# A change to a kernel

A Trainium2 kernel in raw Bass. Each change is traced through the code before it is run; then its result is given, and at the end why.

## The inputs

From the reference program:

~~~python
D_MODEL = 1024
BATCH = 1
SEQ = 256
DEPTH = 2
N_MEM = 256
HEAD_DIM = 64
MIX_WIDTH = D_MODEL
MEM_HEADS = 4
MEM_WIDTH = MEM_HEADS * HEAD_DIM
MAIN_WIDTH = MIX_WIDTH - MEM_WIDTH
SB_HEADS = MAIN_WIDTH // HEAD_DIM
CONV_WIDTH = 3
D_FF = -(-8 * D_MODEL // (3 * 256)) * 256
N_A_LAYERS = DEPTH // 2
N_B_LAYERS = DEPTH - N_A_LAYERS
BLOCK_Q = 128
EPS = 1e-6
CHUNK = 64
N_META = 16
Q_BLOCK = 128
N_MIXERS = 3
NEG_INF = -1e30
REL_BUCKETS = 32
REL_MAX_DIST = 128
REL_HEADS = 16
D_FF_2 = 2816
A_HEADS = 8
A_HD = 64
A_VD = 2 * A_HD
B_HEADS = 16
B_Q_RANK = 256
B_KV_RANK = 256
B_VD = 64
IDX_HEADS = 8
IDX_DIM = 64
TOPK_MAX = 256
C_Q_HEADS = 16
C_KV_HEADS = 2
C_GROUP = C_Q_HEADS // C_KV_HEADS
C_HD = 64
WINDOW = 128
WINDOW_CHUNKS = -(-WINDOW // CHUNK)
C_BEHIND = WINDOW_CHUNKS * CHUNK
_drawn_inputs = setup_inputs
def setup_inputs(seed=0):
    out = dict(first_inputs(seed))
    for name, value in second_inputs(seed + 1).items():
        if name != "x":
            out[name + "_2"] = value
    return out
def setup_inputs(seed=0):
    import zlib
    import numpy as np
    out = dict(_drawn_inputs(seed))
    spreads = {}
    factors = {'kv_norm': 2.742, 'mem_norm': 5.979, 'b_q_norm_2': 8.0}
    for name, (base, spread) in spreads.items():
        noise = np.random.default_rng([zlib.crc32(name.encode()), seed]).standard_normal(out[name].shape)
        drawn = base * np.exp(spread * noise) if base else spread * noise
        out[name] = __import__('jax').numpy.asarray(drawn.astype(out[name].dtype))
    for name, factor in factors.items():
        out[name] = (out[name] * factor).astype(out[name].dtype)
    return out
~~~

## The kernel

This version passes the check below. Parts that the changes do not touch are left out, as marked.

~~~python
from contextlib import ExitStack
import numpy as np
import concourse.bass as bass
from concourse import mybir
F32 = mybir.dt.float32
F32R = mybir.dt.float32r
ACT = mybir.ActivationFunctionType
ALU = mybir.AluOpType
AX = mybir.AxisListType
P = 128
D = 1024
KT = D // P
SEQ = 256
# ... lines 14 to 17 left out
F = 2816
FT = F // P
# ... lines 20 to 22 left out
MEM = 256
EPS = 1e-6
HEADS = 16
# ... lines 26 to 28 left out
SLOT = 3 * KT * P
# ... lines 30 to 33 left out
LOG = KEYS_A + TOK + META
# ... lines 35 to 47 left out
        self.name, self.count, self.dmas, self.size, self.first = name, count, dmas, size, None
class Chunks:
    def __init__(self, stages):
        self.stages, self.at, self.landed = stages, [], []
        total = [0, 0]
        for st in stages:
# ... lines 54 to 73 left out
def two_blocks(nc, A, out):
    st, chunks = plan()
# ... lines 76 to 78 left out
    def sem(name):
        return ctx.enter_context(nc.semaphore(name))
    with ctx:
        x = sb("x", [P, KT, TOK])
        xg, y = sb("xg", [P, 2, KT, TOK], F32R), sb("y", [P, 2, KT, TOK], F32R)
        raw = [sb(f"raw{s}", [P, SLOT]) for s in range(2)]
        w_hi = [sb(f"w_hi{s}", [P, SLOT], F32R) for s in range(2)]
        w_lo = [sb(f"w_lo{s}", [P, SLOT], F32R) for s in range(2)]
        rstd, lnv, ssq, sq = sb("rstd", [P, TOK]), sb("lnv", [P, TOK]), sb("ssq", [P, TOK]), sb("sq", [P, 2, TOK])
        ident, ones, halves, tri = (sb(n, [P, P]) for n in ("ident", "ones", "halves", "tri"))
# ... lines 89 to 92 left out
        with ExitStack() as one:
# ... lines 94 to 101 left out
            with ExitStack() as ph:
                qkv = sb("qkv", [P, 2, 3, SEQ], F32, ph)
                cu, cy = sb("cu", [P, 2, SEQ + 2], F32, ph), sb("cy", [P, 2, SEQ], F32, ph)
                vn, pm, ptm = sb("vn", [P, 2, P], F32, ph), sb("pm", [P, 4, MEM], F32, ph), sb("ptm", [P, 2, 2 * SEQ], F32, ph)
                nm1, sm1, rs1 = (sb(n, [P, 4], F32, ph) for n in ("nm1", "sm1", "rs1"))
                zm, sl, spl = (sb(n, [P, 2, 384], F32, ph) for n in ("zm", "sl", "spl"))
# ... lines 108 to 110 left out
        bias = sb("bias", [P, HEADS, LOG])
# ... lines 112 to 139 left out
        ot = bias[:, 0:5, :].rearrange("p h c -> p (h c)")[:, 0:2 * D].rearrange("p (t n) -> p t n", n=D)
        gated_sq, gated_ssq = gu1[:, 0], gu1[:, 1, 0, :]
        meta_sq, meta_ssq = gu1[:, 1, 1, 0:KT * META], gu1[:, 1, 1, KT * META:KT * META + META]
        final_rstd, input_ssq = sq[:, 0, :], sq[:, 1, :]
        bank = ctx.enter_context(nc.psum_tensor("bank", [P, 8, 512], F32))
        scratch = nc.dram_tensor("bias_rows", [HEADS, SPAN], F32, kind="Internal").ap()
        skewed = nc.dram_tensor("bias_copies", [P, HEADS, SPAN], F32, kind="Internal").ap()
        landed = [sem(f"landed{s}") for s in range(2)]
# ... lines 148 to 153 stand in the diff
        x_in, meta_in, vec_first, vec_in = (sem(n) for n in ("x_in", "meta_in", "vec_first", "vec_in"))
        mem_in = [sem(f"mem_in{half}") for half in range(2)]
        rb_in, rows_built, rows_stored, rows_copied = (sem(n) for n in ("rb_in", "rows_built", "rows_stored", "rows_copied"))
        uv_in, bias_cleared, bias_in, bias_ready = sem("uv_in"), sem("bias_cleared"), sem("bias_in"), sem("bias_ready")
        ident_ready, consts, causal_ready = sem("ident_ready"), sem("consts"), sem("causal_ready")
        vecs_turned, gains_ready, meta_turned = sem("vecs_turned"), sem("gains_ready"), sem("meta_turned")
        turned, meta_hi, input_ready = sem("turned"), sem("meta_hi"), sem("input_ready")
        lam_dots, lam_exp = sem("lam_dots"), sem("lam_exp")
        sq_ready, ssq_ready, xg_hi_ready, xg_ready = sem("sq_ready"), sem("ssq_ready"), sem("xg_hi_ready"), sem("xg_ready")
        stats_done, ln_done, rstd_ready = sem("stats_done"), sem("ln_done"), sem("rstd_ready")
        gate_ready, silu_ready = sem("gate_ready"), sem("silu_ready")
        act_full, act_hi_ready, act_ready = sem("act_full"), sem("act_hi_ready"), sem("act_ready")
        y_full, y_hi_ready, y_ready = sem("y_full"), sem("y_hi_ready"), sem("y_ready")
        v_turned, v_ready, o_done = sem("v_turned"), sem("v_ready"), sem("o_done")
        m_scores, m_max, m_exp, m_probs = sem("m_scores"), sem("m_max"), sem("m_exp"), sem("m_probs")
        m_turned, m_pt = sem("m_turned"), sem("m_pt")
        s_scores, s_masked, s_log, s_soft = sem("s_scores"), sem("s_masked"), sem("s_log"), sem("s_soft")
        s_tails, s_loga, s_probs = sem("s_tails"), sem("s_loga"), sem("s_probs")
        a_sq, a_sums, a_rms, a_qk, a_vt, a_v = (sem(n) for n in ("a_sq", "a_sums", "a_rms", "a_qk", "a_vt", "a_v"))
        a_logits, a_max, a_exp, a_pd, a_turned, a_pt = (sem(n) for n in ("a_logits", "a_max", "a_exp", "a_pd", "a_turned", "a_pt"))
        a_o, a_osq, a_osum, a_orms, a_oy = (sem(n) for n in ("a_o", "a_osq", "a_osum", "a_orms", "a_oy"))
        i_cqs, i_cq_sum, i_rcq, i_cq, i_cq_hi, i_cq_ready = (sem(n) for n in ("i_cqs", "i_cq_sum", "i_rcq", "i_cq", "i_cq_hi", "i_cq_ready"))
        i_sq, i_sums, i_rms, i_ckn = (sem(n) for n in ("i_sq", "i_sums", "i_rms", "i_ckn"))
        i_kid, i_kk, i_wt, i_w, i_dot, i_rel, i_score = (sem(n) for n in ("i_kid", "i_kk", "i_wt", "i_w", "i_dot", "i_rel", "i_score"))
        i_vb, i_vb_out, i_mask, i_masked = sem("i_vb"), sem("i_vb_out"), sem("i_mask"), sem("i_masked")
        b_sq, b_sums, b_rq, b_logits, b_max, b_exp = (sem(n) for n in ("b_sq", "b_sums", "b_rq", "b_logits", "b_max", "b_exp"))
        b_p, b_turned, b_pt, b_o = (sem(n) for n in ("b_p", "b_turned", "b_pt", "b_o"))
        out_turned, out_a, out_v, stored = sem("out_turned"), sem("out_a"), sem("out_v"), sem("stored")
        v_step, a_step, g_step = sem("v_step"), sem("a_step"), sem("g_step")
# ... lines 183 to 195 left out
        def width(c):
            return c.stop - c.start
        def tile(t, d, c):
            if isinstance(d, int):
                return t[:, d, c]
            return t[:, bass.ds(d, 1), c].rearrange("p a t -> p (a t)")
        def column(t, d):
            return t[:, d:d + 1] if isinstance(d, int) else t[:, bass.ds(d, 1)]
        def across(ap, n):
            return ap.unsqueeze(1).broadcast_to([ap.shape[0], n, ap.shape[1]])
        def landed_at(stage, i, s):
            return chunks.landed[stage.first + s] + 16 * stage.dmas * i
        def place(g):
            stage, i = chunks.at[g]
            return stage, i // 2, i % 2
        def rows_of(w):
# ... lines 212 to 217 stand in the diff
            return bank[:, {0: 3, 6: 6}.get(e, 7), 0:width(prep_cols[e])]
        WIDE = (0, 1, 5)
        WIDE_SUMS = ("wo0", "down0", "wo1", "down1", "wo3", "down5")
        def is_wide(cols):
            return 2 * width(cols) <= 512
        class FeedForward:
            def __init__(self, n, cols, feeds, scale, acts, gate_up, act_cols):
                self.n, self.cols, self.feeds, self.scale = n, cols, feeds, scale
                self.prep = feeds - 1
                self.pair, (self.hi, self.lo) = acts, parts_of(acts)
                self.gate_up, self.gate, self.up, self.act_cols = gate_up, gate_up[:, 0], gate_up[:, 1], act_cols
                self.wide = is_wide(cols)
                self.smalls = FT * WIDE.index(n) if self.wide else None
                self.ups, self.downs = st[f"up{n}"], st[f"down{n}"]
                self.acts = FT * n
        one_mem = (act1, gu1, slice(0, SEQ))
        two_mem = (act2, gu2, ALL)
        last_mem = (act2, gu2, slice(0, SEQ))
# ... lines 236 to 373 left out
        def _(gp):
# ... lines 375 to 379 left out
            def split(g, a, b):
                slot, t = g % 2, slice(a, b)
                gp.wait_ge(head_ready, g + 1)
                return gp.tensor_tensor(w_lo[slot][:, t], raw[slot][:, t], w_hi[slot][:, t].bitcast(F32), ALU.subtract)
# ... lines 384 to 413 left out
            def input_sums():
                clear_ssq(5)
                settle(gp.memset(gated_ssq, 0.0))
                with gp.Fori(0, KT // 2) as i:
                    for s in range(2):
# ... lines 419 to 421 left out
                        gp.tensor_tensor(ssq[:, REAL], ssq[:, REAL], sq[:, s, REAL], ALU.add).then_inc(ssq_ready, 1)
                        gp.wait_ge(sq_ready, n + 2)
                        gp.tensor_tensor(gated_ssq, gated_ssq, gated_sq[:, s, :], ALU.add).then_inc(ssq_ready, 1)
# ... lines 425 to 429 left out
            gp.wait_ge(rest_ready, 1)
            split(1, n, 2 * n)
            gp.wait_ge(tile_rest, first_tiles(st["mem0"], 1))
            split(1, 2 * n, 3 * n).then_inc(rest_ready, 1)
# ... lines 434 to 440 left out
            def feed_forward(f):
                with gp.Fori(0, FT // 2) as i:
                    for s in range(2):
                        c = 2 * i + s
                        gate, up = f.gate[:, s, f.act_cols], f.up[:, s, f.act_cols]
                        if not f.wide:
                            gp.wait_ge(silu_ready, f.acts + c + 1)
                            gp.wait_ge(drained, f.ups.first + c + 1)
                            gp.tensor_tensor(up, gate, up, ALU.mult).then_inc(act_full, 1)
                        gp.wait_ge(act_hi_ready, f.acts + c + 1)
                        gp.tensor_tensor(tile(f.lo, c, f.act_cols), up, tile(f.hi, c, f.act_cols).bitcast(F32),
                                         ALU.subtract).then_inc(act_ready, 1)
                if f.feeds == 5:
                    gp.wait_ge(bias_in, 8 * 48)
                    settle(gp.memset(bias[0:HD, :, META + HD:KEYS_A], NEG))
                    gp.memset(bias[0:HD, :, KEYS_A + TOK - HD:KEYS_A + TOK], NEG).then_inc(bias_ready, 1)
                    input_sums()
                else:
                    sums(f.feeds)
            def split_chunks(layer):
# ... lines 461 to 467 stand in the diff
            feed_forward(ffns[0])
            gp.wait_ge(weights_used, st["mem1"].first)
            settle(gp.memset(causal[:, :], 0.0))
            gp.affine_select(out=causal[:, 0:SEQ], in_=causal[:, 0:SEQ], compare_op=ALU.is_gt, fill=NEG, base=0,
                             pattern=[[1, SEQ]], channel_multiplier=-1)
            gp.affine_select(out=causal[:, SEQ:384], in_=causal[:, SEQ:384], compare_op=ALU.is_gt, fill=NEG, base=0,
# ... lines 474 to 476 left out
            gp.memset(bias[:, :, COL_M], 0.0).then_inc(bias_cleared, 1)
# ... lines 478 to 480 left out
            gp.wait_ge(rest_ready, g)
            split(g, n, 3 * n // 2)
            gp.wait_ge(tile_rest, first_tiles(st["up2"], 2))
            split(g, 3 * n // 2, 2 * n).then_inc(rest_ready, 1)
            feed_forward(ffns[2])
            for c in range(2, 8):
                g, n = st["diff"].first + c, KT * P
                gp.wait_ge(rest_ready, g)
                split(g, n, 2 * n)
                gp.wait_ge(tile_rest, first_tiles(st["diff"], c))
                split(g, 2 * n, 3 * n).then_inc(rest_ready, 1)
            g = st["wo2"].first + 1
            gp.wait_ge(rest_ready, g)
            split(g, n, 3 * n // 2)
            gp.wait_ge(tile_rest, first_tiles(st["wo2"], 1))
            split(g, 3 * n // 2, 2 * n).then_inc(rest_ready, 1)
# ... lines 497 to 499 left out
            gp.wait_ge(weights_used, st["win"].first + 1)
            for r in range(2):
                gp.dma_start(uv[:, r, :, :], A["b_w_uv_2"][0][:, r * P:(r + 1) * P, :].rearrange("h p n -> p h n")).then_inc(uv_in, 16)
            def add_squares(c):
                gp.wait_ge(drained, st["uq"].first + c + 1)
                gp.tensor_tensor(qs[:, 0:4:2, :], qs[:, 0:4:2, :], qs[:, 1:4:2, :], ALU.add).then_inc(b_sq, 1)
            gp.wait_ge(rest_ready, st["uq"].first + 1)
            split(st["uq"].first + 1, 0, st["uq"].size).then_inc(rest_ready, 1)
            add_squares(0)
            split(st["uq"].first + 2, 0, st["uq"].size).then_inc(rest_ready, 1)
# ... lines 510 to 522 left out
        def _(act):
# ... lines 524 to 530 left out
            def split(stage, pair, s):
                g, slot = stage.first + 2 * pair + s, (stage.first + s) % 2
                act.wait_ge(landed[slot], landed_at(stage, pair, s))
                if not isinstance(g, int) or g >= 2:
                    act.wait_ge(weights_used, g - 1)
                act.activation(w_hi[slot][:, 0:stage.size], raw[slot][:, 0:stage.size], ACT.Copy).then_inc(head_ready, 1)
            def split_ahead(g):
                if g + 2 < len(chunks.at):
                    split(*place(g + 2))
# ... lines 540 to 555 left out
            def inverse_rms(e):
                c = prep_cols[e]
                act.wait_ge(stats_done, e + 1)
                act.activation(lnv[:, c], stats_bank(e), ACT.Ln, bias=eps[:, 0:1], scale=1.0 / D).then_inc(ln_done, 1)
                act.wait_ge(ln_done, e + 1)
                act.activation(rstd_m[:, c] if e == 0 else rstd[:, c], lnv[:, c], ACT.Exp, scale=-0.5).then_inc(rstd_ready, 1)
            def y_head(n, d, c, src):
                act.activation(y_hi[:, d, c], src, ACT.Copy).then_inc(y_hi_ready, 1)
            def tile_ahead(stage):
                g, (_, pair, s) = stage.first + 2, place(stage.first + 2)
                act.wait_ge(landed[g % 2], landed_at(stage, pair, s))
                act.wait_ge(weights_used, g - 3)
                act.activation(w_hi[g % 2][:, AHEAD], raw[g % 2][:, 0:KT * P], ACT.Copy).then_inc(tile_head, 1)
# ... lines 569 to 574 left out
            def split_first(g):
                act.wait_ge(landed[g], chunks.landed[g])
                for a, b, signal in ((0, 1, tile_head), (1, 3, head_ready)):
                    t = slice(a * KT * P, b * KT * P)
                    act.activation(w_hi[g][:, t], raw[g][:, t], ACT.Copy).then_inc(signal, 1)
# ... lines 580 to 587 left out
                    inverse_rms(0)
            split_first(1)
            inverse_rms(1)
            def values_turned(n):
                act.wait_ge(v_turned, n + 1)
                act.activation(vn[:, :, :], bank[:, 6, 0:2 * P].rearrange("p (a b) -> p a b", b=P), ACT.Copy).then_inc(v_ready, 1)
# ... lines 594 to 610 stand in the diff
            def pair_end(n, d):
                act.wait_ge(o_done, n + 1)
                act.activation(y_hi[:, d, REAL], bank[:, 3, 0:SEQ], ACT.Copy).then_inc(y_hi_ready, 1)
# ... lines 614 to 620 stand in the diff
                            act.activation(edots[:, :], dots[:, :], ACT.Exp).then_inc(lam_exp, 1)
                        mem_chain(2 * layer + c)
                        pair_end(attends("mem", 2 * layer + c), 6 + c)
                    elif layer:
                        stick_chain(c - 2)
                        if c == MT + 1:
                            tile_ahead(st["wo1"])
                        pair_end(attends("stick", c - 2), c - 2)
                    else:
                        act.wait_ge(y_full, c - 1)
                        act.activation(y_hi[:, c - 2, REAL], cy[:, c % 2, :], ACT.Copy).then_inc(y_hi_ready, 1)
                if not layer:
                    tile_ahead(st["wo0"])
            def diff_mixer():
                first = st["diff"].first
                def head_of_output(b):
                    act.wait_ge(a_oy, b + 1)
                    act.activation(y_hi[:, b, :], oy[:, :], ACT.Copy).then_inc(y_hi_ready, 1)
                for i in range(10):
                    h, b = i - 1, i - 2
                    if 0 <= h < 8:
                        act.wait_ge(a_sums, h + 1)
                        settle(act.activation(aln[:, :, :], bank[:, 6:8, 0:TOK], ACT.Ln, bias=eps[:, 0:1], scale=1.0 / HD))
                        act.activation(aln[:, :, :], aln[:, :, :], ACT.Exp, scale=-0.5).then_inc(a_rms, 1)
                    if b > 0:
                        head_of_output(b - 1)
                    if b >= 0:
                        act.wait_ge(a_turned, b + 1)
                        act.activation(apt[:, :], bank[:, 3, 0:384], ACT.Copy)
                        act.activation(apt0[:, :], bank[0:META, 4, 0:TOK], ACT.Copy).then_inc(a_pt, 1)
                    if i == 8:
                        g, n = first + 9, KT * P
                        act.wait_ge(landed[g % 2], chunks.landed[g])
                        act.wait_ge(weights_used, g - 1)
                        for q, signal in enumerate((tile_head, head_ready)):
                            t = slice(q * n, (q + 1) * n)
                            act.activation(w_hi[g % 2][:, t], raw[g % 2][:, t], ACT.Copy).then_inc(signal, 1)
# ... lines 658 to 660 left out
                    if 0 <= h < 8:
                        act.wait_ge(a_vt, h + 1)
                        act.activation(avn[0:META, 0, :], bank[0:META, 4, 0:P], ACT.Copy)
                        act.activation(avn[:, 1:3, :], bank[:, 4, P:3 * P].rearrange("p (a b) -> p a b", b=P), ACT.Copy).then_inc(a_v, 1)
# ... lines 665 to 711 left out
            def pick_mixer():
                index()
                first = st["uq"].first
                for i in range(11):
# ... lines 716 to 735 left out
                    if i >= 3:
                        act.wait_ge(b_o, i - 2)
                        act.activation(y_hi[:, i - 3, REAL], bank[:, 2, HD:HD + SEQ], ACT.Copy).then_inc(y_hi_ready, 1)
                    if 1 <= i < 9:
                        act.wait_ge(b_sums, i)
                        settle(act.activation(lq[:, :], bank[:, 5, 384:388], ACT.Ln, bias=eps[:, 0:1], scale=1.0 / 256))
                        act.activation(rq[:, :], lq[:, :], ACT.Exp, scale=-0.5).then_inc(b_rq, 1)
                    if i < 8:
                        act.activation(qs[:, :, :], banks, ACT.Square).then_inc(drained, 1)
# ... lines 745 to 751 left out
            def second_tile(stage):
                g, t = stage.first + 2, slice(KT * P, 2 * KT * P)
                act.wait_ge(weights_used, g - 1)
                act.activation(w_hi[g % 2][:, t], raw[g % 2][:, t], ACT.Copy).then_inc(head_ready, 1)
            def out_projection(n):
                stage, e, c, _ = outs[n]
                for i in range(4):
# ... lines 759 to 763 left out
                    act.wait_ge(drained, stage.first + i + 1)
# ... lines 765 to 769 left out
                split_ahead(stage.first + 3)
            def prepare_input(d, s):
# ... lines 772 to 775 left out
                act.activation(tile(xg_hi, d, REAL), src, ACT.Copy, scale=column(gains, G_REBASE + d)).then_inc(xg_hi_ready, 1)
            def input_rms():
                act.wait_ge(stats_done, 6)
                act.activation(lnv[:, REAL], stats_bank(5), ACT.Ln, bias=eps[:, 0:1], scale=1.0 / D).then_inc(ln_done, 1)
                act.wait_ge(ln_done, 6)
                act.activation(final_rstd[:, REAL], lnv[:, REAL], ACT.Exp, scale=-0.5).then_inc(rstd_ready, 1)
                act.wait_ge(input_ready, 1)
                act.activation(lnv[:, :], input_ssq, ACT.Ln, bias=eps[:, 0:1], scale=1.0 / D).then_inc(ln_done, 1)
                act.wait_ge(ln_done, 7)
# ... lines 785 to 790 stand in the diff
                else:
                    inverse_rms(f.prep)
                tables("silu_and_others")
                def split_halves():
                    slot, n = downs.first % 2, F // 2
                    act.wait_ge(landed[slot], landed_at(downs, 0, 0))
# ... lines 797 to 803 stand in the diff
                    gate = f.gate[:, s, f.act_cols]
# ... lines 805 to 822 stand in the diff
                    act.wait_ge(gate_ready, f.acts + c + 1)
                    gate = f.gate[:, s, f.act_cols]
                    act.activation(gate, gate, ACT.Silu).then_inc(silu_ready, 1)
                if f.wide:
                    up = wide_up
                up(0, 0)
                up(1, 1, lambda: split(ups, 1, 1))
                with act.Fori(1, FT // 2 - 1) as i:
# ... lines 831 to 839 stand in the diff
                    act.activation(meta_sq.rearrange("p (d m) -> p d m", m=META), x[:, :, 0:META], ACT.Square)
                    for d in range(KT):
                        ins = act.activation(xg_hi[:, d, 0:META], x[:, d, 0:META], ACT.Copy, scale=column(gains, G_FFN1 + d))
                    ins.then_inc(meta_hi, 1)
                def down(d, s):
                    if f.feeds < PREPS:
                        act.wait_ge(drained, downs.first + d + 1)
                    if f.feeds == 5:
                        prepare_input(d, s)
                    elif f.feeds < PREPS:
                        prepare(f.feeds, d, s, tile(x, d, f.cols))
                with act.Fori(0, KT // 2 - 1) as i:
                    for s in range(2):
                        split(downs, i + 1, s)
                        down(2 * i + s, s)
                split_ahead(downs.first + KT - 2)
                down(KT - 2, 0)
                down(KT - 1, 1)
                split_ahead(downs.first + KT - 1)
# ... lines 859 to 875 left out
            for n in range(2):
                act.wait_ge(out_turned, n + 1)
                act.activation(ot[:, 0, output_piece(n)], turned_output(n, 0), ACT.Copy).then_inc(out_a, 1)
        @block.vector
        def _(v):
# ... lines 881 to 885 left out
            def split(stage, pair, s):
                g, slot, n = stage.first + 2 * pair + s, (stage.first + s) % 2, stage.size
                v.wait_ge(head_ready, g + 1)
                v.tensor_tensor(w_lo[slot][:, 0:n], raw[slot][:, 0:n], w_hi[slot][:, 0:n].bitcast(F32), ALU.subtract).then_inc(rest_ready, 1)
            def split_ahead(g):
                if g + 2 < len(chunks.at):
                    split(*place(g + 2))
# ... lines 893 to 915 left out
            def split_first_tile(g):
                v.wait_ge(tile_head, g + 1)
                v.tensor_tensor(w_lo[g][:, first_tile], raw[g][:, first_tile], w_hi[g][:, first_tile].bitcast(F32),
                                ALU.subtract).then_inc(tile_rest, 1)
            split_first_tile(0)
            v.wait_ge(head_ready, 1)
            others = slice(KT * P, 3 * KT * P)
            v.tensor_tensor(w_lo[0][:, others], raw[0][:, others], w_hi[0][:, others].bitcast(F32), ALU.subtract).then_inc(rest_ready, 1)
# ... lines 924 to 928 left out
            def other_inputs():
# ... lines 930 to 939 left out
                v.tensor_reduce(dots[:, :], lprod[:, :, :], AX.X, ALU.add).then_inc(lam_dots, 1)
            def lambda_ends():
                v.wait_ge(lam_exp, 1)
                settle(v.tensor_tensor(lam[:, :], edots[:, 0:1], edots[:, 1:2], ALU.subtract))
                settle(v.tensor_scalar(lam[:, :], lam[:, :], 0.8 - 0.6, -1.0, ALU.add, ALU.mult))
            def take(stage, u, p, to, src, factor, scale=None):
                if p < 2:
                    v.wait_ge(parts, 2 * mixer_order(stage, u) + p + 1)
                else:
                    v.wait_ge(weights_used, stage.first + u + 1)
# ... lines 950 to 952 left out
                    ins = v.tensor_tensor(to, src, factor, ALU.mult)
                ins.then_inc(parts_read if p < 2 else drained, 1)
            def mem_chain(u, take, split_next):
                v.wait_ge(m_scores, u + 1)
                v.tensor_reduce(nm1[:, :], bank[:, 4:6, :].rearrange("p e (t m) -> p (e t) m", m=MEM), AX.X, ALU.max, negate=True).then_inc(m_max, 1)
                take(0)
# ... lines 959 to 965 stand in the diff
                take(2)
            def stick_chain(u, take):
                v.wait_ge(s_scores, u + 1)
                if u == 0:
                    v.wait_ge(causal_ready, 1)
                v.scalar_tensor_tensor(out=zm[:, :, :], in0=bank[:, 4:6, 0:384], scalar=HD ** -0.5, in1=across(causal[:, :], 2),
# ... lines 972 to 978 stand in the diff
                v.tensor_tensor(zm[:, :, :], zm[:, :, :], bank[:, 6:8, 0:384], ALU.subtract).then_inc(s_loga, 1)
                take(2)
            def pair_end(y_n, d):
                v.wait_ge(y_hi_ready, y_n + 1)
                v.tensor_tensor(y_lo[:, d, REAL], bank[:, 3, 0:SEQ], y_hi[:, d, REAL].bitcast(F32), ALU.subtract).then_inc(y_ready, 1)
            def convolve(j):
# ... lines 985 to 988 left out
                for k in (1, 2):
                    settle(v.scalar_tensor_tensor(out=cy[:, s, :], in0=cu[:, s, k:SEQ + k], scalar=taps[k], in1=cy[:, s, :],
                                                  op0=ALU.mult, op1=ALU.add))
                v.tensor_tensor(cy[:, s, :], cy[:, s, :], qkv[:, s, 0, :], ALU.mult).then_inc(y_full, 1)
            def first_mixers(layer, e):
                m, main = st[f"mem{layer}"], st["stick" if layer else "conv"]
                y0 = KT * layer
                v.wait_ge(rstd_ready, e + 1 if layer else 1)
# ... lines 997 to 1010 left out
                for c in range(2 + MT):
                    def next_part(p):
                        take_part(c + 1, p)
                    def split_next():
                        if c + 2 not in SHARED[layer]:
                            if c + 1 in SHARED[layer] or not layer and c == 0:
                                v.wait_ge(rest_ready, m.first + c + 2)
                            split_ahead(m.first + c)
# ... lines 1019 to 1152 left out
            def pick_mixer():
# ... lines 1154 to 1156 left out
                for i in range(2, 11):
# ... lines 1158 to 1182 left out
                    if b >= 0:
                        v.wait_ge(y_hi_ready, 3 * KT + b + 1)
                        v.tensor_tensor(y_lo[:, b, REAL], bank[:, 2, HD:HD + SEQ], y_hi[:, b, REAL].bitcast(F32),
                                        ALU.subtract).then_inc(y_ready, 1)
            def add_to_x(d, b, c, scale, added):
                def add(half):
                    return v.scalar_tensor_tensor(out=tile(x, d, c), in0=bank[:, b, half * width(c):(half + 1) * width(c)], scalar=scale,
                                                  in1=tile(x, d, c), op0=ALU.mult, op1=ALU.add)
                if is_wide(c):
                    add(LO).then_inc(x_half, 1)
                    v.wait_ge(x_half, added)
                return add(HI)
            def second_tile(n):
                g, t = outs[n][0].first + 2, slice(KT * P, 2 * KT * P)
                v.wait_ge(head_ready, g + 1)
                v.wait_ge(rest_ready, g)
                v.tensor_tensor(w_lo[g % 2][:, t], raw[g % 2][:, t], w_hi[g % 2][:, t].bitcast(F32), ALU.subtract).then_inc(rest_ready, 1)
            def out_projection(n):
                stage, e, c, _ = outs[n]
                for i in range(4):
                    v.wait_ge(weights_used, stage.first + i + 1)
# ... lines 1204 to 1206 left out
                    ins.then_inc(drained, 1)
                    if i == 0:
                        second_tile(n)
                    elif i < 3:
                        split_ahead(stage.first + i)
# ... lines 1212 to 1216 left out
                split_ahead(stage.first + 3)
            def input_rms():
                v.wait_ge(stats_done, 7)
                v.wait_ge(rstd_ready, 6)
                settle(v.tensor_tensor(input_ssq, stats_bank(6), final_rstd, ALU.mult))
                v.tensor_tensor(input_ssq, input_ssq, final_rstd, ALU.mult).then_inc(input_ready, 1)
                first_tile_of(st["up2"].first + 2)
            def feed_forward(f, before_last=None):
                ups, downs, e = f.ups, f.downs, f.feeds
# ... lines 1226 to 1231 stand in the diff
                if f.acts:
                    v.wait_ge(act_ready, f.acts)
                def split_halves():
                    slot, half = downs.first % 2, F // 2
                    for q, (there, count, signal) in enumerate(((half_head, f.n + 1, half_rest), (head_ready, downs.first + 1, rest_ready))):
                        t = slice(q * half, (q + 1) * half)
                        v.wait_ge(there, count)
                        v.tensor_tensor(w_lo[slot][:, t], raw[slot][:, t], w_hi[slot][:, t].bitcast(F32), ALU.subtract).then_inc(signal, 1)
                def up(c, s, first, split_next):
                    v.wait_ge(weights_used, ups.first + c + 1)
                    if not first:
# ... lines 1243 to 1256 stand in the diff
                    up = wide_up
                def split_next(s):
                    if f.prep != 6:
                        split(ups, 1, s)
                    elif s == 1:
# ... lines 1262 to 1268 stand in the diff
                                               in1=final_rstd[:, REAL], op0=ALU.mult, op1=ALU.mult)
                with v.Fori(1, FT // 2 - 1) as i:
                    for s in range(2):
                        up(2 * i + s, s, False, lambda: split(ups, i + 1, s))
                up(FT - 2, 0, False, split_halves)
                up(FT - 1, 1, False, lambda: split(downs, 0, 1))
                if e == 5:
                    v.wait_ge(meta_hi, 1)
                    for d in range(KT):
                        v.scalar_tensor_tensor(out=xg_lo[:, d, 0:META], in0=x[:, d, 0:META], scalar=column(gains, G_FFN1 + d),
                                               in1=xg_hi[:, d, 0:META].bitcast(F32), op0=ALU.mult, op1=ALU.subtract)
                    v.tensor_reduce(meta_ssq, meta_sq.rearrange("p (d m) -> p m d", m=META), AX.X, ALU.add)
                    settle(v.memset(final_rstd[:, 0:META], 1.0))
                def down(d, s, next_weights=None):
                    v.wait_ge(weights_used, downs.first + d + 1)
                    add_to_x(d, 4 + s, f.cols, f.scale, x_halves(downs) + d + 1 if f.wide else None).then_inc(drained, 1)
                    if next_weights:
                        next_weights()
                    if e < PREPS:
                        prepare(e, d, s, tile(x, d, f.cols))
                with v.Fori(0, KT // 2 - 1) as i:
                    for s in range(2):
                        down(2 * i + s, s, lambda: split(downs, i + 1, s))
                down(KT - 2, 0, lambda: split_ahead(downs.first + KT - 2))
# ... lines 1293 to 1316 left out
        def _(pe):
# ... lines 1318 to 1347 left out
            def operand(e):
                return lambda i, k: pe.wait_ge(xg_ready, xg_first[e] + k + 1)
            def stats(e):
                c = prep_cols[e]
                pe.wait_ge(ssq_ready, KT * (e + 1))
                if e:
                    pe.wait_ge(rstd_ready, e)
                mm(stats_bank(e), lhsT=ones[:, :], rhs=ssq[:, c], start=True, stop=True).then_inc(stats_done, 1)
# ... lines 1356 to 1649 left out
            def pick_steps(c):
                def logits():
# ... lines 1652 to 1657 left out
                    late = 1 if c == 7 else 0
# ... lines 1659 to 1727 left out
            def out_piece(n, i, q, order, before=None, **flags):
                stage, _, cols, _ = outs[n]
# ... lines 1730 to 1733 left out
            def early(n, p, places=range(EARLY)):
# ... lines 1735 to 1737 left out
                else:
                    pe.wait_ge(rest_ready, outs[n][0].first + i + 1)
                if n < 3 and p < 2:
                    pe.wait_ge(parts_read, 16 * (n + 1) - 1 + p)
                else:
                    pe.wait_ge(drained, outs[n][0].first)
# ... lines 1744 to 1748 left out
            def out_projection(n, *done):
                stage, _, _, order = outs[n]
                for i in range(4):
                    g = stage.first + i
                    for q in range(2):
                        if q == 1 or i != 2 or len(done) < 5:
                            pe.wait_ge(drained, max(g - 1, stage.first))
                        if i == 2 and q == 0:
                            pe.wait_ge(tile_rest, first_tiles(stage, i))
                        else:
                            pe.wait_ge(rest_ready, g + 1)
                        if 2 * i + q < len(done):
                            d = done[2 * i + q]
                            ins = out_piece(n, i, q, order[d:], y_there(n, d), start=False)
                        else:
                            ins = out_piece(n, i, q, order, y_there(n) if i == 0 else None)
# ... lines 1765 to 1775 stand in the diff
                            for i, k in enumerate(tiles):
                                if before and q == 0:
                                    before(i, k)
                                wide_head(*at, k, k == 0)
                            if q == 0 and 0 in tiles:
# ... lines 1781 to 1790 stand in the diff
                    for tiles in pieces:
# ... lines 1792 to 1805 stand in the diff
                def acts_there(i, k):
                    if f.wide and k in (0, FT - 4, FT - 2, FT - 1):
                        pe.wait_ge(act_ready, f.acts + {0: FT - 4, FT - 4: FT - 2, FT - 2: FT - 1, FT - 1: FT}[k])
                    elif not f.wide and k in (0, FT - 2):
                        pe.wait_ge(act_ready, f.acts + (FT if k else FT - 2))
                def down(d, s, before):
                    pe.wait_ge(drained, downs.first + d - 1)
                    bank_product(4 + s, (downs.first + s) % 2, 0, f.pair, f.act_cols, range(FT), before).then_inc(weights_used, 1)
                def halves_there(i, k):
                    if k == 0:
                        pe.wait_ge(half_rest, f.n + 1)
                    if k == FT // 2:
                        pe.wait_ge(rest_ready, downs.first + 1)
                    acts_there(i, k)
                down(0, 0, halves_there)
                pe.wait_ge(rest_ready, downs.first + 2)
                down(1, 1, acts_there)
                with pe.Fori(1, KT // 2 - 1) as i:
                    for s in range(2):
                        pe.wait_ge(rest_ready, downs.first + 2 * i + s + 1)
                        down(2 * i + s, s, None)
                for s in range(2):
# ... lines 1828 to 1830 left out
                    pe.wait_ge(rest_ready, downs.first + d + 1)
# ... lines 1832 to 1845 left out
            def output(n):
                for i, d in enumerate(range(KT - LAST, KT) if n else range(KT - LAST)):
                    pe.wait_ge(drained, ffns[5].downs.first + d + 1)
# ... lines 1849 to 1866 left out
~~~

## The check

Each version is built for the chip and then run in the instruction-level simulator with its race detector on. The run must end, and the outputs must be finite and agree with the reference within bounds. A version can fail by a data race, a semaphore race, a deadlock, NaN or inf, wrong values, a read of memory that it has not written, or a refusal by the build. The simulator fills memory that was never written with NaN and refuses most reads of bytes that still belong to an earlier tile. The race detector takes semaphore waits and drains, with what follows from them, as order. Queue order serves between TensorE's matmuls and transposes, except in the row-tile case below; on another engine it does not order a compute instruction's write after an earlier compute instruction's read, whatever the distance. It also counts as data races, when nothing orders them, two engines on one PSUM bank and 32-partition quadrant, reads included; two matmuls from different row tiles of one tiling mode into one bank and quadrant; and two Pool instructions in which different Q7 cores both read or both write the same 16 partitions, the cores being counted from each operand's start partition. A wait on an engine's compute instruction covers its earlier compute instructions. Most reads of SBUF or PSUM bytes last written under another tensor's name are refused, padding included.

## Change 1, to the kernel above

~~~diff
--- before.py
+++ after.py
@@ -148,6 +148,7 @@
         head_ready, rest_ready = sem("head_ready"), sem("rest_ready")
         half_head, half_rest = sem("half_head"), sem("half_rest")
         tile_head, tile_rest = sem("tile_head"), sem("tile_rest")
+        stick_head = sem("stick_head")
         weights_used, drained = sem("weights_used"), sem("drained")
         x_half, small_out = sem("x_half"), sem("small_out")
         parts, parts_read = sem("parts"), sem("parts_read")
@@ -212,6 +213,9 @@
             return w.rearrange({1: "(t p) -> t p", 2: "l (t p) -> (l t) p"}[len(w.shape)], p=P)
         def x_halves(stage):
             return KT * WIDE_SUMS.index(stage.name) if stage.name in WIDE_SUMS else None
+        def mem_exps(q):
+            return bank[:, 4 + q // 2, (q % 2) * MEM:(q % 2 + 1) * MEM]
+        soft_tail = bank[:, 4:6, 0:384]
         def input_tile(n):
             return bank[:, n // 2, (n % 2) * SEQ:(n % 2 + 1) * SEQ]
         def stats_bank(e):
@@ -461,7 +465,13 @@
                 for c in SHARED[layer]:
                     g = st[f"mem{layer}"].first + c
                     gp.wait_ge(rest_ready, g)
-                    split(g, 0, place(g)[0].size).then_inc(rest_ready, 1)
+                    if layer and c >= 4:
+                        t = slice(0, KT * P)
+                        gp.wait_ge(stick_head, c - 3)
+                        gp.tensor_tensor(w_lo[g % 2][:, t], raw[g % 2][:, t], w_hi[g % 2][:, t].bitcast(F32), ALU.subtract)
+                        split(g, KT * P, place(g)[0].size).then_inc(rest_ready, 1)
+                    else:
+                        split(g, 0, place(g)[0].size).then_inc(rest_ready, 1)
             split_chunks(0)
             sums(2)
             gp.wait_ge(rows_stored, 16)
@@ -594,17 +604,25 @@
             def mem_chain(u):
                 act.wait_ge(m_max, u + 1)
                 for q in range(4):
-                    ins = act.activation(pm[:, q, :], bank[:, 4 + q // 2, (q % 2) * MEM:(q % 2 + 1) * MEM], ACT.Exp,
-                                         bias=nm1[:, q:q + 1], accum_out=sm1[:, q:q + 1])
+                    exps = mem_exps(q)
+                    ins = act.activation(exps, exps, ACT.Exp, bias=nm1[:, q:q + 1], accum_out=sm1[:, q:q + 1])
                 ins.then_inc(m_exp, 1)
                 values_turned(attends("mem", u))
                 act.wait_ge(m_turned, u + 1)
                 act.activation(ptm[:, :, :], bank[:, 6:8, :], ACT.Copy).then_inc(m_pt, 1)
+            def split_first_tile(g):
+                act.wait_ge(landed[g % 2], chunks.landed[g])
+                act.wait_ge(weights_used, g - 1)
+                act.activation(w_hi[g % 2][:, 0:KT * P], raw[g % 2][:, 0:KT * P], ACT.Copy).then_inc(stick_head, 1)
+            def split_others(g):
+                t = slice(KT * P, place(g)[0].size)
+                act.activation(w_hi[g % 2][:, t], raw[g % 2][:, t], ACT.Copy).then_inc(head_ready, 1)
             def stick_chain(u):
                 act.wait_ge(s_masked, u + 1)
                 settle(act.activation(sl[:, :, :], zm[:, :, :], ACT.Abs))
                 settle(act.activation(sl[:, :, :], sl[:, :, :], ACT.Exp, scale=-1.0))
-                act.activation(sl[:, :, :], sl[:, :, :], ACT.Ln, bias=ones[:, 0:1]).then_inc(s_log, 1)
+                act.activation(soft_tail, sl[:, :, :], ACT.Ln, bias=ones[:, 0:1]).then_inc(s_log, 1)
+                split_others(st["mem1"].first + u + 4)
                 values_turned(attends("stick", u))
                 act.wait_ge(s_loga, u + 1)
                 act.activation(sl[:, :, :], zm[:, :, :], ACT.Exp).then_inc(s_probs, 1)
@@ -614,7 +632,10 @@
             def first_mixers(layer):
                 m = st[f"mem{layer}"]
                 for c in range(2 + MT):
-                    split_ahead(m.first + c)
+                    if layer and c >= 2:
+                        split_first_tile(m.first + c + 2)
+                    else:
+                        split_ahead(m.first + c)
                     if c < 2:
                         if not layer and c == 0:
                             act.wait_ge(lam_dots, 1)
@@ -785,6 +806,16 @@
                 act.activation(rstd[:, :], lnv[:, :], ACT.Exp, scale=-0.5).then_inc(rstd_ready, 1)
             def feed_forward(f):
                 ups, downs = f.ups, f.downs
+                def smalls_out(c, s):
+                    n = width(f.cols)
+                    act.wait_ge(weights_used, ups.first + c + 1)
+                    if not isinstance(c, int) or c > 1:
+                        act.wait_ge(act_ready, f.acts + c - 1)
+                    elif f.acts:
+                        act.wait_ge(act_ready, f.acts)
+                    act.activation(f.gate_up[:, :, s, f.act_cols], bank[:, 2 * s:2 * s + 2, n:2 * n], ACT.Copy).then_inc(small_out, 1)
+                if f.wide:
+                    smalls_out(0, 0)
                 split(ups, 1, 0)
                 if f.prep == 6:
                     input_rms()
@@ -797,7 +828,7 @@
                     act.wait_ge(weights_used, downs.first - 1)
                     for q, signal in enumerate((half_head, head_ready)):
                         act.activation(w_hi[slot][:, q * n:(q + 1) * n], raw[slot][:, q * n:(q + 1) * n], ACT.Copy).then_inc(signal, 1)
-                def up(c, s, split_next=None):
+                def up(c, s, split_next=None, split_last=None):
                     if split_next:
                         split_next()
                     act.wait_ge(gate_ready, f.acts + c + 1)
@@ -805,18 +836,14 @@
                     act.activation(gate, gate, ACT.Silu).then_inc(silu_ready, 1)
                     act.wait_ge(act_full, f.acts + c + 1)
                     act.activation(tile(f.hi, c, f.act_cols), f.up[:, s, f.act_cols], ACT.Copy).then_inc(act_hi_ready, 1)
+                    if split_last:
+                        split_last()
                 def act_head(c, s):
                     act.wait_ge(act_full, f.acts + c + 1)
                     act.activation(tile(f.hi, c, f.act_cols), f.up[:, s, f.act_cols], ACT.Copy).then_inc(act_hi_ready, 1)
                 def wide_up(c, s, split_next=None):
-                    n = width(f.cols)
-                    act.wait_ge(weights_used, ups.first + c + 1)
-                    if not isinstance(c, int) or c > 1:
-                        act.wait_ge(act_ready, f.acts + c - 1)
-                    elif f.acts:
-                        act.wait_ge(act_ready, f.acts)
-                    act.activation(f.gate_up[:, :, s, f.act_cols], bank[:, 2 * s:2 * s + 2, n:2 * n], ACT.Copy).then_inc(small_out, 1)
                     if not isinstance(c, int) or c:
+                        smalls_out(c, s)
                         act_head(c - 1, 1 - s)
                     if split_next:
                         split_next()
@@ -831,9 +858,12 @@
                     for s in range(2):
                         up(2 * i + s, s, lambda: split(ups, i + 1, s))
                 up(FT - 2, 0, split_halves)
-                up(FT - 1, 1, lambda: split(downs, 0, 1))
                 if f.wide:
+                    up(FT - 1, 1)
                     act_head(FT - 1, 1)
+                    split(downs, 0, 1)
+                else:
+                    up(FT - 1, 1, split_last=lambda: split(downs, 0, 1))
                 tables("natural_log_exp_and_others")
                 if f.feeds == 5:
                     act.wait_ge(act_ready, f.acts + FT)
@@ -959,7 +989,7 @@
                 v.wait_ge(m_exp, u + 1)
                 settle(v.reciprocal(rs1[:, :], sm1[:, :]))
                 for q in range(4):
-                    ins = v.tensor_scalar(pm[:, q, :], pm[:, q, :], rs1[:, q:q + 1], None, ALU.mult)
+                    ins = v.tensor_scalar(pm[:, q, :], mem_exps(q), rs1[:, q:q + 1], None, ALU.mult)
                 ins.then_inc(m_probs, 1)
                 split_next()
                 take(1)
@@ -972,7 +1002,7 @@
                                        op0=ALU.mult, op1=ALU.add).then_inc(s_masked, 1)
                 take(0)
                 v.wait_ge(s_log, u + 1)
-                v.scalar_tensor_tensor(out=spl[:, :, :], in0=zm[:, :, :], scalar=0.0, in1=sl[:, :, :],
+                v.scalar_tensor_tensor(out=spl[:, :, :], in0=zm[:, :, :], scalar=0.0, in1=soft_tail,
                                        op0=ALU.max, op1=ALU.add).then_inc(s_soft, 1)
                 take(1)
                 v.wait_ge(s_tails, u + 1)
@@ -1226,6 +1256,15 @@
                 n = width(f.cols)
                 if f.prep == 6:
                     input_rms()
+                def add_smalls(c, s):
+                    both = f.gate_up[:, :, s, f.act_cols]
+                    v.wait_ge(small_out, f.smalls + c + 1)
+                    v.tensor_tensor(both, bank[:, 2 * s:2 * s + 2, 0:n], both, ALU.add).then_inc(drained, 1)
+                late = f.prep in (2, 4, 8, 11)
+                if f.wide:
+                    add_smalls(0, 0)
+                if late:
+                    split(ups, 1, 0)
                 v.wait_ge(rstd_ready, f.prep + 1)
                 if f.prep == 6:
                     settle(v.tensor_tensor(rstd[:, :], rstd[:, :], final_rstd, ALU.mult))
@@ -1243,14 +1282,16 @@
                         v.wait_ge(act_ready, f.acts + c - 1)
                     v.tensor_tensor(f.gate[:, s, f.act_cols], bank[:, 2 * s, 0:n], rstd[:, f.cols], ALU.mult).then_inc(gate_ready, 1)
                     v.tensor_tensor(f.up[:, s, f.act_cols], bank[:, 2 * s + 1, 0:n], rstd[:, f.cols], ALU.mult).then_inc(drained, 1)
-                    split_next()
+                    if split_next:
+                        split_next()
                 def wide_up(c, s, first, split_next):
                     both, gate, full = f.gate_up[:, :, s, f.act_cols], f.gate[:, s, f.act_cols], f.up[:, s, f.act_cols]
-                    v.wait_ge(small_out, f.smalls + c + 1)
-                    v.tensor_tensor(both, bank[:, 2 * s:2 * s + 2, 0:n], both, ALU.add).then_inc(drained, 1)
+                    if not isinstance(c, int) or c:
+                        add_smalls(c, s)
                     v.wait_ge(drained, ups.first + c + 1)
                     v.tensor_tensor(both, both, across(rstd[:, f.cols], 2), ALU.mult).then_inc(gate_ready, 1)
-                    split_next()
+                    if split_next:
+                        split_next()
                     v.wait_ge(silu_ready, f.acts + c + 1)
                     v.tensor_tensor(full, gate, full, ALU.mult).then_inc(act_full, 1)
                 if f.wide:
@@ -1262,7 +1303,7 @@
                         v.wait_ge(rest_ready, ups.first + 3)
                         split(ups, 1, s)
                 for s in range(2):
-                    up(s, s, True, lambda: split_next(s))
+                    up(s, s, True, None if late and s == 0 else lambda: split_next(s))
                 if f.prep == 6:
                     for d in range(KT):
                         v.scalar_tensor_tensor(out=x[:, d, REAL], in0=x[:, d, REAL], scalar=gains[:, G_FINAL + d:G_FINAL + d + 1],
@@ -1765,11 +1806,11 @@
                     ins.then_inc(weights_used, 1)
             def feed_forward(f, before_last=None):
                 ups, downs, n = f.ups, f.downs, width(f.cols)
-                def wide_up(c, s, before=None):
+                def wide_up(c, s, before=None, between=None):
                     pe.wait_ge(head_ready, ups.first + c + 1)
                     pe.wait_ge(drained, ups.first + c - 1)
                     slot = (ups.first + s) % 2
-                    pieces = [range(KT)] if before is None else [range(KT - 2), range(KT - 2, KT)]
+                    pieces = [range(KT)] if before is None else [range(3), range(3, KT - 2), range(KT - 2, KT)]
                     for tiles in pieces:
                         for q in range(2):
                             at = (2 * s + q, slot, q * KT * P, xg, f.cols)
@@ -1781,10 +1822,12 @@
                                 pe.wait_ge(rest_ready, ups.first + c + 1)
                             for k in tiles:
                                 ins = wide_rest(*at, k, k == KT - 1)
+                            if between and q == 0:
+                                between()
                     ins.then_inc(weights_used, 1)
-                def up(c, s, before=None):
+                def up(c, s, before=None, between=None):
                     if f.wide:
-                        return wide_up(c, s, before)
+                        return wide_up(c, s, before, between)
                     pe.wait_ge(rest_ready, ups.first + c + 1)
                     pe.wait_ge(drained, ups.first + c - 1)
                     pieces = [range(KT)] if before is None else [range(KT - 2), range(KT - 2, KT)]
@@ -1792,14 +1835,20 @@
                         for q in range(2):
                             ins = product(bank[:, 2 * s + q, 0:n], (ups.first + s) % 2, q * KT * P, xg, f.cols, tiles,
                                           before if q == 0 else None, start=0 in tiles, stop=KT - 1 in tiles)
+                            if between and q == 0:
+                                between()
                     ins.then_inc(weights_used, 1)
                 if f.prep == 6:
                     up(0, 0, operand(5))
                     input_stats()
+                    up(1, 1)
+                elif f.prep == 9:
+                    up(0, 0, operand(f.prep))
+                    stats(f.prep)
+                    up(1, 1)
                 else:
                     up(0, 0, operand(f.prep))
-                    stats(f.prep)
-                up(1, 1)
+                    up(1, 1, between=lambda: stats(f.prep))
                 with pe.Fori(1, FT // 2) as i:
                     for s in range(2):
                         up(2 * i + s, s)
~~~

### Trace

1. The hunks in order, without judgement.
- A new semaphore `stick_head`.
- `mem_exps(q)` and `soft_tail` name PSUM banks 4 and 5.
- Pool `split_chunks`: for layer 1 and c >= 4, tile 0 waits on `stick_head`, and the other tiles go through `split`.
- ACT `mem_chain`: Exp is written in place in banks 4-5. `stick_chain`: Ln is written to `soft_tail`, followed by `split_others`. `first_mixers`: `split_first_tile` for c >= 2.
- ACT `feed_forward`: `smalls_out` is pulled out of `wide_up` and `smalls_out(0, 0)` moves to the front. `split(downs, 0, 1)` moves to the end of the last up step, with separate wide and other forms.
- DVE: exps and softplus tails are read from PSUM; `add_smalls` is pulled out; `late` moves `split(ups, 1, 0)` ahead of the rstd wait; `split_next` may be None.
- PE: three pieces in the first wide up; `stats` moves into `up(1, 1)`, except for preps 6 and 9.

2. Exps in PSUM. ACT waits `m_max`, so DVE's max read of banks 4-5 is over, and each Exp then reads and writes its own 256 columns. fp32 ScalarE writes to PSUM are legal. DVE reads them after `act ... m_exp`. Can PE overwrite banks 4-5 before DVE has read them? The next unit's scores need parts taken by `take(1)` or `take(2)`, which DVE issues after the `m_probs` instructions; the PE score lines are left out. `pm` is now written only by DVE, after `m_exp`. No printed line leaves the exps unordered.

3. Stick tails. `soft_tail` is [P, 2, 384], the shape of `sl`. ACT writes it after `s_masked`, which DVE's read of the scores increments. DVE reads it after `s_log`, with one PSUM input (`in1`) beside SBUF `zm`, so the limit of one PSUM tensor input, stated by the Trainium skill's PSUM page, is kept. ACT rewrites `sl` only after `s_loga`, which follows DVE's `s_log` wait and so the Ln's completion. This closes.

4. Stick weight splits. At c = 2 ACT runs `split_first_tile(m.first + 4)`, raising `stick_head` to 1, and `stick_chain(0)` runs `split_others(m.first + 4)`. Pool for c = 4 waits `stick_head` 1, and for c = 7 waits 4. At c = 7 ACT handles m.first + 9, the second chunk of wo1, with tiles from KT*P to `size`. The counts agree. `split_first_tile` waits `weights_used` at g - 1, so the slot's previous chunk has been used. Could a DVE `split_next` ahead of `stick_chain` block on the later `head_ready`? The call site and `SHARED` are left out, so nothing rests on it.

5. Front of the wide feed-forward. ACT `smalls_out(0, 0)` waits `weights_used` at ups.first + 1. The following `split(ups, 1, 0)` is chunk ups.first + 2 and waits for that same value, so no new dependence is added. `small_out` reaches smalls + 1, then DVE `add_smalls(0, 0)` raises `drained` to ups.first + 1. For later networks ACT's wait on `act_ready` at f.acts orders the rewrite of `gate_up` after the old readers, and DVE inherits it through `small_out`.

6. Early DVE split for preps 2, 4, 8 and 11. DVE waits `head_ready` at ups.first + 3, which ACT gives right after `smalls_out(0, 0)` (or first, if not wide), before `inverse_rms`. `rest_ready` for chunk 1 came from `split_ahead(stage.first + 3)` of the out projection, so the order of increments holds. The s = 0 call then passes None, so chunk 2 is split once.

7. PE stats. In `up(1, 1)` there is one piece, so `between` runs once, after q = 0. Stats use bank 7 and up(1, 1) uses banks 2 and 3. Ahead of the stats, `up(1, 1)` needs only chunk ups.first + 1 and `drained` at ups.first. ACT's `inverse_rms` comes after chunk 2's split, which needs only chunk 0 used. No cycle here. The three pieces keep k rising from 0 to 7, with start at 0 and stop at 7.

8. Middle trip, wide, c = 10. DVE: `add_smalls`, the rstd product with `gate_ready`, `split(ups, 6, 0)`, then the wait on `silu_ready` and `act_full`. ACT: `smalls_out(10)`, `act_head(9)`, `split(ups, 6, 0)`, then `gate_ready` and Silu. ACT's split comes before its Silu of c = 10 and needs only act_full for c = 9, which DVE gave a trip earlier. The trip runs through.

9. Last trip, wide, c = FT - 1 = 21, network 0, acts = 0. DVE's call is untouched: `up(FT - 1, 1, False, lambda: split(downs, 0, 1))`. In its `wide_up`, `split_next()` stands before `v.wait_ge(silu_ready, f.acts + c + 1)` and before `v.tensor_tensor(full, gate, full, ALU.mult).then_inc(act_full, 1)`. The split handles g = downs.first + 1, so `v.wait_ge(head_ready, g + 1)` waits for downs.first + 2.

10. Who raises `head_ready` to downs.first + 2? ACT's `split_halves` raises it for downs.first, giving downs.first + 1, since its first half signals `half_head`. The next increment is ACT's `split(downs, 0, 1)`. In the new order ACT runs `up(FT - 1, 1)`, then `act_head(FT - 1, 1)`, then that split. `act_head` waits `act.wait_ge(act_full, f.acts + c + 1)`, that is 22.

11. Can `act_full` reach 22 from elsewhere? Pool increments it only under `if not f.wide`. For a wide network DVE alone does, once per c. DVE has given 21 (c = 0 to 20) and stands at the `head_ready` wait in front of the 22nd. ACT does finish Silu of c = 21, because `gate_ready` precedes DVE's split, but Silu raises only `silu_ready`. So DVE waits for ACT's split and ACT waits for DVE's product: a closed cycle. The removed form passed `lambda: split(downs, 0, 1)` as ACT's `split_next`, ahead of Silu, which gave DVE its increment.

12. The non-wide form, for comparison: ACT's `split_last` waits on `act_full` from Pool, which needs `silu_ready` and `drained`. DVE raises `drained` before its `split_next`. No cycle there.

13. Ranking. The cycle of steps 9 to 11 is certain on every schedule and is met in the first feed-forward, which is wide (`WIDE = (0, 1, 5)`). The earlier layer-0 changes show no fault in the printed lines, and the stick changes are reached only after it. The forecast is a deadlock between ACT and DVE at c = 21 of network 0.

Verdict before the run: it deadlocks (chance of passing: 3 in 100).

### Result

The version deadlocked.

~~~text
DeadlockException: Deadlock detected!
simulate(): machine quiescent with 12 timeline(s) still parked — deadlock:
  Core 0: PL waits for ACT, ACT waits for PL.
  The program has branches, so an instruction said to be still to come may never run.
  Core 0: PL is stuck at I-13449 (FusedRegOps, just before kernel.py:455): act_hi_ready (Sem150) is 21 and must be >= 22. ACT I-1958 (Activation, kernel.py:843) would add 1, but ACT is stuck at it; 30 more instructions would add to it.
  Core 0: ACT is stuck at I-1958 (Activation, kernel.py:843): act_full (Sem149) is 21 and must be >= 22. PL I-1289 (TensorTensor, kernel.py:453) would add 1, but comes 89 instructions after I-13449, where PL is stuck; 18 more instructions would add to it.
  Core 0: SP is stuck at I-13381 (FusedRegOps, just before kernel.py:304): rest_ready (Sem103) is 35 and must be >= 36. PL I-1124 (TensorTensor, kernel.py:387) would add 1, but comes 21 instructions after I-13449, where PL is stuck; 91 more instructions would add to it.
  Core
~~~

## Trying a fix

Steps 9 to 11 found it: ACT at kernel.py:843, `act_head`, sees `act_full` 21 and needs 22; PL's `act_hi_ready` 21 follows. The PL supplier is non-wide; DVE's line is cut. Deferring DVE's split until after its product keeps ACT's new order.

~~~diff
--- before.py
+++ after.py
@@ -1313,5 +1313,6 @@
                         up(2 * i + s, s, False, lambda: split(ups, i + 1, s))
                 up(FT - 2, 0, False, split_halves)
-                up(FT - 1, 1, False, lambda: split(downs, 0, 1))
+                up(FT - 1, 1, False, None)
+                split(downs, 0, 1)
                 if e == 5:
                     v.wait_ge(meta_hi, 1)
~~~

DVE now waits only for Silu before raising `act_full` to 22, so `act_head` completes and ACT's split frees DVE's. `rest_ready` keeps its order and count, and the non-wide order is unchanged. The patch adds little risk. What the deadlock hid weighs more: the layer 1 `stick_head` handshake against DVE's left-out split call, and the earlier `smalls_out` in networks 1 and 5. A pass is still more likely than not. Chance of passing: 80 in 100.

The patched version passed the check.

The run confirms that the cycle is gone and that the `stick_head` hunk and the early `smalls_out` pass with the rest; no hunk was run alone, and the patched version was not run on a chip. The patch cures the fault. It gives up DVE's split ahead of the `silu_ready` wait in the last wide trip. The forecast's "waits only for Silu" is false: `small_out` and `drained` are awaited too. Its `stick_head` risk guessed at left-out lines.

## Why change 1 failed

The deciding rule is in the code: two in-order queues may not each hold, behind a wait on the other, the increment that the other needs. Before the change ACT's `split(downs, 0, 1)` stood ahead of its Silu and its last `act_head`, so DVE's split never waited on DVE's own later product. A chip would hang as well; the Trainium skill's page on debugging hangs lists an unsatisfiable set of semaphore waits as a cause. Not run there.

The trace in hindsight. The forecast was right, by the right cause. Steps 9 to 11 decided it, with correct counts: 22 for `act_full`, downs.first + 2 for `head_ready`. The printed message shows only the first; DVE's wait on `head_ready` is read from the code, and the passing patch, which moves just that split, bears it out.

Step 8 is false in "needs only act_full for c = 9": ACT's `split(ups, 6, 0)` also waits for `landed`, and for `weights_used` at ups.first + 11. Step 7 is false in "needs only chunk 0 used": the same `landed` wait stands there. Neither changes the verdict.

Step 12's non-wide order of instructions is the same in the patched version, whose pass bears out that it does not deadlock in the simulator. That pass also leaves steps 2 and 4 without a reported fault; both rested on left-out lines, the PE score waits and `SHARED`.

To carry over. When an increment is moved behind a wait, check whether the engine that must satisfy that wait first waits, directly or through others, for the moved increment, in each form (here wide and non-wide) and at the last trip.
